# A change to a kernel

A Trainium2 kernel in raw Bass for eight cores. Each change is traced through the code before it is run; then its result is given, and at the end why.

## The inputs

From the reference program:

~~~python
D_MODEL = 2048
BATCH = 2
SEQ = 4096
DEPTH = 1
HEAD_DIM = 128
N_HEADS = D_MODEL // HEAD_DIM
N_MOBA_HEADS = N_HEADS // 2
N_FOX_HEADS = N_HEADS - N_MOBA_HEADS
W_MOBA = N_MOBA_HEADS * HEAD_DIM
W_FOX = N_FOX_HEADS * HEAD_DIM
IN_COLS = 3 * W_MOBA + 3 * W_FOX + N_FOX_HEADS
MOBA_BLOCK = 256
MOBA_TOPK = 3
MOBA_Q_CHUNK = 32
FOX_Q_BLOCK = 128
FOX_GATE_BIAS = 2.0
ROPE_THETA = 10000.0
N_MEM = 256
N_XATTN_HEADS = 4
XATTN_DIM = N_XATTN_HEADS * HEAD_DIM
D_FF = 5632
CONV_WIDTH = 3
RMS_EPS = 1e-6
NEG = -1e30
SCALE = 1.0 / math.sqrt(HEAD_DIM)
def setup_inputs(seed: int = 0) -> dict:
    key = jax.random.key(seed)
    ks = jax.random.split(key, 20)
    f32 = jnp.float32
    def nrm(k, shape, fan_in):
        return jax.random.normal(k, shape, f32) * (fan_in ** -0.5)
    def gain(k, shape):
        return 1.0 + 0.02 * jax.random.normal(k, shape, f32)
    return {
        "x": jax.random.normal(ks[0], (BATCH, SEQ, D_MODEL), f32),
        "mem": jax.random.normal(ks[1], (BATCH, N_MEM, D_MODEL), f32),
        "attn_norm_g": gain(ks[2], (DEPTH, D_MODEL)),
        "w_in": nrm(ks[3], (DEPTH, D_MODEL, IN_COLS), D_MODEL),
        "b_f": FOX_GATE_BIAS + 0.1 * jax.random.normal(ks[4], (DEPTH, N_FOX_HEADS), f32),
        "w_o": nrm(ks[5], (DEPTH, W_MOBA + W_FOX, D_MODEL), W_MOBA + W_FOX),
        "xattn_norm_g": gain(ks[6], (DEPTH, D_MODEL)),
        "mem_norm_g": gain(ks[7], (DEPTH, D_MODEL)),
        "w_cq": nrm(ks[8], (DEPTH, D_MODEL, XATTN_DIM), D_MODEL),
        "w_ckv": nrm(ks[9], (DEPTH, D_MODEL, 2 * XATTN_DIM), D_MODEL),
        "w_co": nrm(ks[10], (DEPTH, XATTN_DIM, D_MODEL), XATTN_DIM),
        "ffn_norm_g": gain(ks[11], (DEPTH, D_MODEL)),
        "w_up": nrm(ks[12], (DEPTH, D_MODEL, 2 * D_FF), D_MODEL),
        "conv_w": nrm(ks[13], (DEPTH, CONV_WIDTH, 2 * D_FF), CONV_WIDTH),
        "conv_b": 0.02 * jax.random.normal(ks[14], (DEPTH, 2 * D_FF), f32),
        "w_down": nrm(ks[15], (DEPTH, D_FF, D_MODEL), D_FF),
        "final_norm_g": gain(ks[16], (D_MODEL,)),
    }
~~~

## The kernel

This version passes the check below. Parts that the changes do not touch are left out, as marked.

~~~python
import numpy as np
import ml_dtypes
import concourse.bass as bass
import concourse.mybir as mybir
from concourse.bass_utils import run_bass_kernel_spmd
F32 = mybir.dt.float32
BF16 = mybir.dt.bfloat16
AF = mybir.ActivationFunctionType
ALU = mybir.AluOpType
AX = mybir.AxisListType
NPBF = ml_dtypes.bfloat16
D = 2048
KC = 16
NH = 16
SQ = 258
NQ = 4 * SQ
NX = 4 * 1026
SCALE = 1.0 / float(np.sqrt(128.0))
NEGM = -30000.0
DFF = 5632
NFC = 44
CW = 344
ORDER = [0, 8, 1, 2, 3] + list(range(9, 16)) + [4, 5, 6, 7]
MOBA = [h < 8 for h in ORDER]
MI = [sum(MOBA[:p]) for p in range(NH)]
FI = [p - MI[p] for p in range(NH)]
MAC = []
for _s in range(4):
    MAC += [(_s, 4 * _s)] + [(_s, b) for b in range(4 * _s + 4) if b != 4 * _s]
ENDS = [3, 11, 23, 39]
NM = 40
def _nfix(i):
    s, b = MAC[i]
    return int(b == 4 * s or b == 4 * s + 3 or b == 4 * s - 1)
FIXES = [sum(_nfix(k) for k in range(i)) for i in range(NM + 1)]
ROPE = [('K', 0), ('Q', 0), ('K', 1), ('K', 2), ('Q', 1), ('K', 3), ('K', 4), ('Q', 2), ('K', 5), ('K', 6), ('Q', 3), ('K', 7)]
SEQ = "K0 V0 Q0 K1 V1 K2 V2 Q1 K3 V3 K4 V4 Q2 K5 K6 V5 Q3 K7 V6 G0 V7 T0 T1".split()
MEM_A = 6
NT = 32
PRO = {NT + 3: ['T0', 'T1']}
for _g in range(8):
    PRO[4 * _g + 4] = ['K%d' % _g] + (['v%d' % (_g - 1)] if 1 <= _g < 7 else [])
    PRO[4 * _g + 5] = ['V%d' % _g] + (['G0'] if _g == 7 else [])
    PRO[4 * _g + 6] = ['z%d' % _g] + (['Q%d' % (_g // 2)] if _g % 2 == 0 else [])
    if _g < 6:
        PRO[4 * _g + 7] = ['k%d' % _g]
NPRO = NT + 4
ROPE_PRO = {r: next(n for n in PRO if kind + str(i) in PRO[n]) for r, (kind, i) in enumerate(ROPE)}
UNITS = [(int(u[0] in 'kv'), u[0].upper(), int(u[1])) for _n in sorted(PRO) for u in PRO[_n] if u[0] != 'z']
NU0 = len(UNITS)
STEPS = {1: {3: [('Q', 0, 2, None)], 5: [('Q', 1, 2, None)], 8: [('K', 6, 0, None)], 9: [('K', 6, 1, None)], 12: [('Q', 2, 2, None)],
             15: [('K', 7, 0, None)], 16: [('K', 7, 1, None)], 19: [('Q', 3, 2, None)],
             22: [('V', 6, 0, None)], 23: [('V', 6, 1, None)], 26: [('V', 7, 0, None)], 27: [('V', 7, 1, None)]}}
UNITS += [(1, kind, idx) for k in sorted(STEPS[1]) for kind, idx, half, pr in STEPS[1][k] if half]
for _p in range(2, NH):
    seq = [u for u in SEQ if MOBA[_p] or u[0] not in 'GT']
    if _p == MEM_A:
        seq = seq[:seq.index('V3')] + ['S0'] + seq[seq.index('V3'):]
    if MEM_A < _p <= MEM_A + 4:
        seq = seq + ['M%d' % (2 * (_p - MEM_A - 1)), 'M%d' % (2 * (_p - MEM_A - 1) + 1)]
    UNITS += [(_p, u[0], int(u[1])) for u in seq]
    step, at = 1, {}
    pend = None
    for u in seq:
        kind, idx = u[0], int(u[1])
        rope = MOBA[_p] and kind in 'KQ'
        if kind in 'KV':
            at.setdefault(step, []).append((kind, idx, 0, pend))
            at.setdefault(step + 1, []).append((kind, idx, 1, None))
            step += 2
            pend = ROPE.index((kind, idx)) if rope else None
        elif kind == 'Q':
            at.setdefault(step, []).append((kind, idx, 2, pend))
            step += 1
            pend = ROPE.index((kind, idx)) if rope else None
        elif kind == 'M':
            at.setdefault(38 + idx % 2, []).append((kind, idx, 2, None))
        else:
            at.setdefault(step if kind == 'T' else step - 1, []).append((kind, idx, 2, None))
    STEPS[_p] = at
UNO = {u: i for i, u in enumerate(UNITS)}
BANK, PREV = [], []
_last = {}
for _i, _u in enumerate(UNITS):
    b = (0, 1, 4, 5)[_i % 4] if _i < NU0 else (_i - NU0) % 2
    BANK.append(b)
    PREV.append(_last.get(b))
    _last[b] = _i
UDONE = lambda p, kind, idx: UNO[(p, kind, idx)] + 1
LASTU = [max(i for i, u in enumerate(UNITS) if u[0] == p) + 1 for p in range(NH)]
VS = [u for u in UNITS if u[1] == 'V']
VN = {u: i + 1 for i, u in enumerate(VS)}
KQ1 = [u[1:] for u in UNITS if u[0] == 1 and u[1] in 'KQ']
KQN = lambda p, kind, idx: 12 * FI[p] + (KQ1.index((kind, idx)) if p == 1 else ROPE.index((kind, idx))) + 1
XB = ['MABCNABC'[n % 8] for n in range(24)] + list('MBNCMSNM')
XPREV = [max([m for m in range(n) if XB[m] == XB[n]], default=None) for n in range(NT)]
XUSE = [XB[:n + 1].count(XB[n]) for n in range(NT)]
STG = [('w', 0, 0), ('w', 0, 2), ('p', 1, 0), ('p', 1, 2), ('w', 0, 1), ('x', 29, 0), ('w', 1, 1), ('w', 1, 0), ('w', 1, 2)]
for _p in range(NH - 2):
    if _p == MEM_A - 1:
        STG += [('s', 0, 0), ('s', 1, 0), ('n', 0, 0), ('n', 1, 0)]
    if MEM_A <= _p < MEM_A + 4:
        STG += [('m', 2 * (_p - MEM_A), 0), ('m', 2 * (_p - MEM_A) + 1, 0)]
    STG += [('w', _p + 2, 1), ('w', _p + 2, 0), ('w', _p + 2, 2)]
STGNO = {u: i for i, u in enumerate(STG)}
CASTNO = {u: sum(v[0] in 'wmp' for v in STG[:i]) + 1 for u, i in STGNO.items()}
NCAST = sum(v[0] in 'wmp' for v in STG)
def wfirst(p, kind, idx):
    if p == 1:
        return {('K', 0): ('p', 1, 0), ('V', 0): ('p', 1, 2), ('Q', 0): ('w', 1, 1), ('K', 6): ('w', 1, 0), ('V', 6): ('w', 1, 2)}.get((kind, idx))
    return ('w', p, 'KQV'.index(kind)) if idx == 0 else None
WS = [('o', c, 0) for c in range(16)] + [('q', h, 0) for h in range(4)] + [('c', k, 0) for k in range(4)]
WS += [('u', c, g) for c in range(NFC) for g in range(2)] + [('d', c, q) for c in range(16) for q in range(4)]
WSNO = {u: i for i, u in enumerate(WS)}
def _ws_eng(u):
    if u[0] == 'o':
        return 'pool' if u[1] < 3 else 'act'
    if u[0] == 'q':
        return 'act'
    if u[0] == 'c':
        return 'pool'
    if u[0] == 'u':
        return 'pool' if u[2] == 0 or u[1] < 2 else 'act'
    return 'pool' if u[2] % 2 == 0 else 'act'
WSENG = [_ws_eng(u) for u in WS]
WSVAL = [WSENG[:i + 1].count(WSENG[i]) for i in range(len(WS))]
YPOOL = [0, 1, 2, 3, 4]
YDVE = list(range(5, 16))
YORD = [5, 6, 0, 7, 8, 1, 9, 10, 2, 11, 12, 3, 13, 14, 4, 15]
RING2 = [('q', 0, h) for h in range(4)]
for _cg in range(3):
    for _h in range(4):
        if _cg < 2:
            RING2.append(('q', _cg + 1, _h))
        if _cg >= 1:
            RING2 += [('c', _cg - 1, 4 * _h + k) for k in range(4)]
RING2 += [('c', 2, c) for c in range(16)]
R2NO = {u: i for i, u in enumerate(RING2)}
def build_program():
    nc = bass.Bass("TRN2", target_bir_lowering=False, dynamic_dma_scratch_size=512)
    pe, act, dve, pool, sp = nc.tensor, nc.scalar, nc.vector, nc.gpsimd, nc.sync
    def din(name, shape, dt=F32):
        return nc.dram_tensor(name, list(shape), dt, kind="ExternalInput").ap()
    xo_d = din("xo", [4, 128, KC * 130]); xr_d = din("xr", [28, 128, KC * 128]); xh_d = din("xh", [4, 128, 4 * NQ])
    mem_d = din("memT", [2, 128, 8 * 256])
    gains_d = din("gains", [128, 5 * 16])
    wh_d = din("wh", [NH, 3, 128, KC * 128]); wz_d = din("wz", [128, KC * 8])
    wo_d = din("wo", [16, 128, KC * 128]); wcq_d = din("wcq", [4, 128, KC * 128]); wckv_d = din("wckv", [8, 128, KC * 128])
    wco_d = din("wco", [4, 128, D]); wup_d = din("wup", [NFC, 2, 128, KC * 128]); wdn_d = din("wdn", [16, 4, 128, 11 * 128])
    csk_d = din("csk", [8, 128, 1024]); csq_d = din("csq", [4, 128, 2 * SQ])
    convw_d = din("convw", [128, 88 * 3]); convb_d = din("convb", [128, 88]); bf_d = din("bfr", [128, 8])
    kbias_d = din("kbias", [128, 32]); halov_d = din("halov", [128, 1]); order_d = din("order4", [128, 128]); trif_d = din("trif", [128, 128])
    pastb_d = din("pastbias", [128, 144]); past01_d = din("past01", [128, 144], BF16); own01_d = din("own01", [128, 144], BF16)
    identb_d = din("identb", [128, 128], BF16); rperm_d = din("rperm", [128, 128], BF16); onesb_d = din("onesb", [128, 128], BF16)
    onesf_d = din("onesf", [128, 128]); triext_d = din("triext", [128, 130], BF16); hm_d = din("hm", [128, 4], BF16)
    esel_d = din("esel", [128, 16 * 128], BF16)
    y_d = nc.dram_tensor("y", [16, 128, 1024], F32, kind="ExternalOutput").ap()
    mixT_d = nc.dram_tensor("mixT_d", [NH, 128, NQ], BF16, kind="Internal").ap()
    hres_d = nc.dram_tensor("hres_d", [16, 128, NQ], F32, kind="Internal").ap()
# ... lines 160 to 168 left out
    s_yout = sem("y_out")
    s_wc, s_wpool, s_wact = sem("head_weights"), sem("w_by_pool"), sem("w_by_act")
    s_eps, s_sq, s_sum, s_ln, s_rs, s_xn, s_mem0 = (sem(n) for n in ("eps", "sq", "sumsq", "ln", "rstd", "xn", "masks_clear"))
    s_z, s_zb, s_ze, s_sp, s_cum, s_Tb, s_E, s_Es, s_C = (sem(n) for n in ("z", "zb", "zexp", "softplus", "cum_psum", "totals", "E_psum", "E", "C"))
# ... lines 173 to 186 left out
    def place(name, shape, dt, off=None):
        n = int(np.prod(shape[1:])) * (4 if dt == F32 else 2)
        if off is None:
            off = top[0]
            top[0] = (off + n + 31) // 32 * 32
        return nc.alloc_sbuf_tensor_at("sb_" + name, list(shape), dt, offset=off), off
    def new(name, shape, dt):
        return place(name, shape, dt)[0]
    def over(name, shape, dt, off):
        return place(name, shape, dt, off)[0]
# ... lines 197 to 239 left out
    kT, V, qT, maskT = [kT0, kT1], [V0_, V1_], [q0, q1], [m0, m1]
# ... lines 241 to 248 left out
    XCOL = {'A': 1540, 'B': 1668, 'C': 1796}
# ... lines 250 to 283 left out
    a3 = [aXg + 4096 * c for c in range(8)] + [aK1 + 4096 * c for c in range(4)] + [aQ, aQ + 4128, aCs, aCs + 4128]
    h3 = [over("h3_%d" % c, [128, 1024], F32, a3[c]) for c in range(16)]
    sq3 = [over("sq3_%d" % i, [128, 1024], F32, aX + 4096 * i) for i in range(2)]
    acc3 = over("acc3", [128, 1024], F32, aMisc)
    rstd3 = over("rstd3", [128, 1024], F32, aK2)
    pst = nc.alloc_psum_tensor("ps", [128, 8 * 512], F32)
    ps = pst[:].rearrange("p (b n) -> p b n", b=8)
    psb = pst[:].bitcast(BF16).rearrange("p (b n) -> p b n", b=8)
    gain = lambda k, c: gains[:, k, c:c + 1]
    G_ATTN, G_MEM, G_X, G_FFN, G_FIN = range(5)
    xcol = lambda n: (1026 * (n // 8) + (0 if n % 8 == 0 else 2 + 128 * (n % 8)), 130 if n % 8 == 0 else 128)
    kcol = lambda g: 1026 * (g // 2) + 2 + 512 * (g % 2)
    vcol = lambda kt: 1026 * (kt // 8) + 2 + 128 * (kt % 8)
    RN = lambda p, r: 12 * MI[p] + r
    def xtile(n, q):
        b, w = XB[n], xcol(n)[1]
        if b == 'N':
            return xtN[q][:]
        t = {'M': xtM, 'S': xtS}.get(b)
        return t[:, 8 * q:8 * q + 8, 0:w] if t is not None else xv[:, 8 * q:8 * q + 8, XCOL[b]:XCOL[b] + 128]
    def xt_in(e, n):
        if XB[n] == 'S':
            e.wait_ge(s_stg, 16 * (STGNO[('x', 29, 0)] + 1))
        else:
            e.wait_ge(s_xt['MABCN'.index(XB[n])], (32 if XB[n] == 'N' else 16) * XUSE[n])
    rope_n = lambda r: 512 if ROPE[r][0] == 'K' else SQ
    def bank_free(e, i):
        if PREV[i] is None:
            return
        p, kind, idx = UNITS[PREV[i]]
        if kind in 'KQ':
            if MOBA[p]:
                e.wait_ge(s_rot, RN(p, ROPE.index((kind, idx))) + 1)
            else:
                e.wait_ge(s_kq, KQN(p, kind, idx))
        elif kind == 'V':
            e.wait_ge(s_V, VN[(p, 'V', idx)])
        elif kind == 'G':
            e.wait_ge(s_gm, MI[p] + 1)
        elif kind == 'T':
            e.wait_ge(s_mT, 3 * MI[p] + (1 if idx == 0 else 3))
        elif kind == 'S':
            e.wait_ge(s_mln, 1)
        else:
            e.wait_ge(s_kv2, idx + 1)
    def ws_cast(e, u):
        w = WSNO[u]
        e.wait_ge(s_wpool if WSENG[w] == 'pool' else s_wact, WSVAL[w])
    def sp_x(n):
        b = XB[n]
        if XPREV[n] is not None:
            sp.wait_ge(s_xn, XPREV[n] + 1)
        if n % 8 == 0:
            sp.dma_start(out=xtM[:], in_=xo_d[n // 8].rearrange("p (k c) -> p k c", k=KC)).then_inc(s_xt[0], 16)
            return
        src = xr_d[7 * (n // 8) + n % 8 - 1].rearrange("p (k c) -> p k c", k=KC)
        if b == 'S':
            sp.wait_ge(s_wc, CASTNO[('w', 0, 1)])
            sp.dma_start(out=xtS[:], in_=src).then_inc(s_stg, 16)
        elif b == 'N':
            for q in range(2):
                sp.dma_start(out=xtN[q][:], in_=src[:, 8 * q:8 * q + 8, :]).then_inc(s_xt[4], 16)
        else:
            dst = xtM[:, :, 0:128] if b == 'M' else xv[:, :, XCOL[b]:XCOL[b] + 128]
            sp.dma_start(out=dst, in_=src).then_inc(s_xt['MABC'.index(b)], 16)
    def sp_stage(u):
        i = STGNO[u]
        if i:
            pk, pi, pj = STG[i - 1]
            if pk in 'wmp':
                sp.wait_ge(s_wc, CASTNO[STG[i - 1]])
            elif pk == 'x':
                sp.wait_ge(s_xn, pi + 1)
            elif pk == 's':
                sp.wait_ge(s_msq, pi + 1)
            else:
                sp.wait_ge(s_memn, pi + 1)
        kind, a, b = u
        src = wh_d[a, b] if kind in 'wp' else (wckv_d[a] if kind == 'm' else mem_d[a])
        sp.dma_start(out=stage[:], in_=src).then_inc(s_stg, 16)
    def sp_cs(p, r):
        R = RN(p, r)
        if R >= 2:
            sp.wait_ge(s_rope, R - 1)
        if p == 12 and r < 2:
            sp.wait_ge(s_unit, UDONE(MEM_A + 4, 'M', 7))
        kind, i = ROPE[r]
        if kind == 'K':
            sp.dma_start(out=cs[R % 2][:], in_=csk_d[i]).then_inc(s_cs[R % 2], 16)
        else:
            sp.dma_start(out=cs[R % 2][:, 0:2 * SQ], in_=csq_d[i]).then_inc(s_cs[R % 2], 16)
    def sp_mix(e):
        p, s = e // 4, e % 4
        sp.wait_ge(s_mix, e + 1)
        sp.dma_start(out=mixT_d[p, :, SQ * s:SQ * (s + 1)], in_=mixo[e % 2][:]).then_inc(s_mixout[e % 2], 16)
    def sp_ws(u):
        w = WSNO[u]
        kind, a, b = u
        if w >= 3:
            ws_cast(sp, WS[w - 3])
        elif w < 2:
            sp.wait_ge(s_pv, NM * 15)
        else:
            sp.wait_ge(s_wc, NCAST)
        n = 11 * 128 if kind == 'd' else 2048
        src = {'o': wo_d, 'q': wcq_d, 'c': wco_d}[kind][a] if kind in 'oqc' else (wup_d[a, b] if kind == 'u' else wdn_d[a, b])
        sp.dma_start(out=ws[w % 3][:, 0:n], in_=src).then_inc(s_ws[w % 3], 16)
    def sp_before():
        sp_x(0)
        for t_, d_ in [(identb, identb_d), (rperm, rperm_d), (onesb, onesb_d), (triext, triext_d), (hm, hm_d), (halov, halov_d), (onesf, onesf_d),
                       (gains, gains_d.rearrange("p (a b) -> p a b", a=5)), (trif, trif_d), (order4, order_d), (bfr, bf_d),
                       (wzf, wz_d.rearrange("p (a b) -> p a b", a=KC)), (kbias, kbias_d.rearrange("p (a b) -> p a b", a=4))]:
            sp.dma_start(out=t_[:], in_=d_).then_inc(s_const, 16)
        sp_x(1)
        sp_stage(('w', 0, 0))
        for n in range(2, NPRO):
            if n < NT:
                sp_x(n)
            if n == 3:
                sp_cs(0, 0)
                sp_cs(0, 1)
            if n in (4, 6, 7, 8):
                sp_stage(STG[(4, 6, 7, 8).index(n) + 1])
            if n == 12:
                sp.wait_ge(s_eps, 2)
                for t_, d_ in [(pastb, pastb_d), (past01, past01_d), (own01, own01_d)]:
                    sp.dma_start(out=t_[:], in_=d_).then_inc(s_const2, 16)
            for r in range(2, 12):
                if ROPE_PRO[r - 2] + 5 == n:
                    sp_cs(0, r)
        sp.wait_ge(s_xn, NT)
        sp.dma_start(out=esel[:], in_=esel_d).then_inc(s_esel, 16)
        for b in (1, 0, 2):
            sp_stage(('w', 1, b))
    def sp_heads():
        rope_end = {}
        for k, items in STEPS[2].items():
            for kind, i, half, pr in items:
                if pr is not None:
                    rope_end[pr] = k
        for p in range(NH - 1):
            a = p + 1
            for k in range(NM):
                if MOBA[a]:
                    for r in range(2, 12):
                        if rope_end[r - 2] + 1 == k:
                            sp_cs(a, r)
                if p == MEM_A - 1 and k in (1, 4, 8, 24):
                    sp_stage({1: ('s', 0, 0), 4: ('s', 1, 0), 8: ('n', 0, 0), 24: ('n', 1, 0)}[k])
                if MEM_A <= p < MEM_A + 4 and k in (2, 6):
                    sp_stage(('m', 2 * (p - MEM_A) + (k == 6), 0))
                if p + 2 < NH and k in (28 if p == MEM_A - 1 else 12, 32, 35):
                    sp_stage(('w', p + 2, {32: 0, 35: 2}[k] if k >= 32 else 1))
                if k in (7, 15, 27):
                    sp_mix(4 * p + (7, 15, 27).index(k))
                if k == 3 and p:
                    sp_mix(4 * p - 1)
                if k == 38 and a + 1 < NH and MOBA[a + 1]:
                    sp_cs(a + 1, 0)
                    sp_cs(a + 1, 1)
            if p == 10:
                sp.wait_ge(s_unit, UDONE(MEM_A + 4, 'M', 7))
                sp.dma_start(out=esel[:], in_=esel_d).then_inc(s_esel, 16)
        sp_mix(59)
        sp.wait_ge(s_unit, LASTU[15])
        for i in range(2):
            sp.wait_ge(s_mixout[i], 16 * 30)
        sp.dma_start(out=mixT[:, 0:15, :], in_=mixT_d[0:15].rearrange("h p n -> p h n")).then_inc(s_mixin, 16)
        for i in range(3):
            sp_ws(('o', i, 0))
            sp.dma_start(out=hT[:, 4 * i:4 * i + 4, :], in_=xh_d[i].rearrange("p (k c) -> p k c", k=4)).then_inc(s_hin[i], 16)
        sp.dma_start(out=hT[:, 12:16, :], in_=xh_d[3].rearrange("p (k c) -> p k c", k=4)).then_inc(s_hin[3], 16)
    def sp_after():
        for c in range(3, 16):
            sp_ws(('o', c, 0))
            if c == 4:
                sp.wait_ge(s_mix, 64)
                sp.dma_start(out=convw[:], in_=convw_d.rearrange("p (a b) -> p a b", b=3)).then_inc(s_conv, 16)
                sp.dma_start(out=convb[:], in_=convb_d).then_inc(s_conv, 16)
        for h in range(4):
# ... lines 464 to 466 left out
        for c in range(NFC):
            sp_ws(('u', c, 0))
            sp_ws(('u', c, 1))
            if 2 <= c < 10:
                for i in range(2 * (c - 2), 2 * (c - 2) + 2):
                    sp.wait_ge(s_h2, 33 + i)
                    sp.dma_start(out=hres_d[i], in_=hT[:, i, :]).then_inc(s_hout, 16)
        for q in range(4):
            sp_ws(('d', 0, q))
        sp.wait_ge(s_hout, 256)
        sp.wait_ge(s_u, 2 * NFC)
        sp.wait_ge(s_aT, 2 * NFC)
        for c in range(16):
            src = hres_d[c].rearrange("p (s n) -> p s n", s=4)[:, :, 2:SQ]
            sp.dma_start(out=h3[c][:].rearrange("p (s n) -> p s n", s=4), in_=src).then_inc(s_hback[c], 16)
            if c + 1 < 16:
                for q in range(4):
                    sp_ws(('d', c + 1, q))
        for half in range(2):
            for i, c in enumerate(YORD):
                if c in YPOOL:
                    sp.wait_ge(s_yp, len(YPOOL) * half + YPOOL.index(c) + 1)
                else:
                    sp.wait_ge(s_y, len(YDVE) * half + YDVE.index(c) + 1)
                sp.dma_start(out=y_d[c][:, 512 * half:512 * half + 512], in_=h3[c][:, 512 * half:512 * half + 512]).then_inc(s_yout, 16)
        sp.wait_ge(s_yout, 512)
    def pool_cast(u):
        kind, a, b = u
        pool.wait_ge(s_stg, 16 * (STGNO[u] + 1))
        if kind == 'p':
            pool.tensor_copy(out=wvp if b else wkp, in_=stage[:].rearrange("p (a b) -> p a b", a=KC)).then_inc(s_wc, 1)
        elif kind == 'w':
            if a:
                pool.wait_ge(s_unit, UDONE(a - 1, 'KQV'[b], (7, 3, 7)[b]))
            pool.tensor_copy(out=(wk, wq, wvv)[b][:].rearrange("p a b -> p (a b)"), in_=stage[:]).then_inc(s_wc, 1)
        else:
            if a < 2:
                pool.wait_ge(s_pv, NM * (MEM_A - 1))
            else:
                pool.wait_ge(s_unit, UDONE(MEM_A + a // 2, 'M', a - 2))
            pool.tensor_copy(out=wm[a % 2][:].rearrange("p a b -> p (a b)"), in_=stage[:]).then_inc(s_wc, 1)
    def pool_cos(p, r):
        R, n = RN(p, r), rope_n(r)
        pool.wait_ge(s_cs[R % 2], 16 * (R // 2 + 1))
        pool.wait_ge(s_kbf, R + 1)
        pool.tensor_tensor(out=cs[R % 2][:, 0:n], in0=kbf[R % 2][:, 0:n], in1=cs[R % 2][:, 0:n], op=ALU.mult).then_inc(s_cos, 1)
    def pool_ws(u, dst):
        w = WSNO[u]
        pool.wait_ge(s_ws[w % 3], 16 * (w // 3 + 1))
        pool.tensor_copy(out=dst, in_=ws[w % 3][:, 0:(11 * 128 if u[0] == 'd' else 2048)]).then_inc(s_wpool, 1)
    def flat(t):
        return t.rearrange("p a b -> p (a b)")
    def pool_before():
        pool.memset(tiny[:], 1e-30)
        pool.memset(epsc[:], 1e-6).then_inc(s_eps, 1)
        pool.wait_ge(s_const, 16 * 13)
        pool.tensor_copy(out=wzb[:], in_=wzf[:]).then_inc(s_eps, 1)
        for u in STG[0:5]:
            pool_cast(u)
        for n in range(NPRO):
            for u in PRO.get(n, []):
                if u[0] in 'KQ':
                    pool_cos(0, ROPE.index((u[0], int(u[1]))))
        pool.wait_ge(s_xn, NT)
        for i in range(2):
            pool.memset(maskT[i][:], 0.0).then_inc(s_mem0, 1)
        for b in (1, 0, 2):
            pool_cast(('w', 1, b))
    def pool_heads():
        for p in range(NH - 1):
            a = p + 1
            for k in range(NM):
                for kind, i, half, pr in STEPS[a].get(k, []):
                    if MOBA[a] and kind in 'KQ' and half:
                        pool_cos(a, ROPE.index((kind, i)))
                if MEM_A <= p < MEM_A + 4 and k in (6, 10):
                    pool_cast(('m', 2 * (p - MEM_A) + (k == 10), 0))
                if p + 2 < NH and k in (31, 34, 37):
                    pool_cast(('w', p + 2, {31: 1, 34: 0, 37: 2}[k]))
            if p == 10:
                pool.wait_ge(s_unit, UDONE(MEM_A + 4, 'M', 7))
                for i in range(2):
                    pool.memset(maskT[i][:], 0.0).then_inc(s_mclr, 1)
    def pool_after():
        for c in range(3):
            if c == 0:
                pool.wait_ge(s_unit, LASTU[15])
            pool_ws(('o', c, 0), flat(wob[c][:]))
        pool.wait_ge(s_pv, NM * 16)
        for c in range(16):
            pool.wait_ge(s_h1, c + 1)
            pool.tensor_scalar(out=xg[:, c, :], in0=hT[:, c, :], scalar1=gain(G_X, c), scalar2=None, op0=ALU.mult).then_inc(s_xg, 1)
            pool.wait_ge(s_sq1, c + 1)
            if c == 0:
                pool.tensor_copy(out=acc1[:], in_=sq1[0][:]).then_inc(s_acc, 1)
            else:
                pool.wait_ge(s_acc, c)
                pool.tensor_tensor(out=acc1[:], in0=acc1[:], in1=sq1[c % 2][:], op=ALU.add).then_inc(s_acc, 1)
        pool.wait_ge(s_wo, 16)
        for k in range(4):
            pool_ws(('c', k, 0), wco[:, k, :])
        for cg in range(3):
            for c in range(16):
                if c == 0:
                    pool.wait_ge(s_r2, R2NO[('q', cg, 3)] + 1)
                pool.wait_ge(s_h2, 16 * cg + c + 1)
                pool.tensor_scalar(out=xg[:, c, CW * cg:CW * (cg + 1)], in0=hT[:, c, CW * cg:CW * (cg + 1)], scalar1=gain(G_FFN, c), scalar2=None, op0=ALU.mult).then_inc(s_xg2, 1)
            if cg < 2:
                pool.wait_ge(s_acc, 16)
                pool_ws(('u', cg, 0), flat(wg[cg][:]))
                pool_ws(('u', cg, 1), flat(wu[cg][:]))
        for c in range(2, NFC):
            pool.wait_ge(s_u, 2 * (c - 1))
            pool_ws(('u', c, 0), flat(wg[c % 2][:]))
        for c in range(16):
            for q in (0, 2):
                if c == 1:
                    pool.wait_ge(s_u, 2 * NFC)
# ... lines 585 to 597 left out
    def pool_acc3(c):
        pool.wait_ge(s_sq3, c + 1)
        if c == 0:
            pool.tensor_copy(out=acc3[:], in_=sq3[0][:]).then_inc(s_acc3, 1)
        else:
            pool.wait_ge(s_acc3, c)
            pool.tensor_tensor(out=acc3[:], in0=acc3[:], in1=sq3[c % 2][:], op=ALU.add).then_inc(s_acc3, 1)
    def pe_perm(p, r):
        R, n = RN(p, r), rope_n(r)
        i = UNO[(p,) + ROPE[r]]
        pe.wait_ge(s_kbf, R + 1)
        pe.matmul(ps[:, BANK[i], 0:n], lhsT=rperm[:], rhs=kbf[R % 2][:, 0:n], start=True, stop=True).then_inc(s_perm, 1)
    def pe_rows(p, kind, idx, lo, hi):
        i = UNO[(p, kind, idx)]
        w, c0, n = (wkp if p == 1 and idx < 6 else wk, kcol(idx), 512) if kind == 'K' else (wq, 1026 * idx, SQ)
        for kc in range(lo, hi):
            ins = pe.matmul(ps[:, BANK[i], 0:n], lhsT=w[:, kc, :], rhs=xnT[:, kc, c0:c0 + n], start=(kc == 0), stop=(kc == KC - 1))
        if hi == KC:
            ins.then_inc(s_unit, 1)
    def pe_vtiles(p, idx, lo, hi):
        i = UNO[(p, 'V', idx)]
        w = wvp if p == 1 and idx < 6 else wvv
        for t in range(lo, hi):
            c0 = vcol(4 * idx + t)
            for kc in range(KC):
                ins = pe.matmul(ps[:, BANK[i], 128 * t:128 * t + 128], lhsT=xnT[:, kc, c0:c0 + 128], rhs=w[:, kc, :], start=(kc == 0), stop=(kc == KC - 1))
        if hi == 4:
            ins.then_inc(s_unit, 1)
    def pe_gate(p):
        i = UNO[(p, 'G', 0)]
        bank_free(pe, i)
        pe.wait_ge(s_ksumb, 8 * (MI[p] + 1))
        pe.wait_ge(s_rope, 12 * (MI[p] + 1))
        for t in range(9):
            c0 = min(128 * t, NQ - 128)
            ins = pe.matmul(ps[:, BANK[i], 16 * t:16 * t + 16], lhsT=qT[p % 2][:, c0:c0 + 128], rhs=ksumb[:], start=True, stop=True)
        ins.then_inc(s_unit, 1)
    def pe_maskT(p, idx):
        i = UNO[(p, 'T', idx)]
        bank_free(pe, i)
        pe.wait_ge(s_maskv, MI[p] + 1)
        for t in range(4 * idx, 4 + 5 * idx):
            ins = pe.transpose(out=psb[0:32, BANK[i], 128 * (t - 4 * idx):128 * (t - 4 * idx) + 128], in_=maskv[:, t, :], identity=identb[:])
        ins.then_inc(s_unit, 1)
    def pe_memsum():
        i = UNO[(MEM_A, 'S', 0)]
        bank_free(pe, i)
        pe.wait_ge(s_msq, 2)
        for kc in range(KC):
            ins = pe.matmul(ps[:, BANK[i], 0:256], lhsT=onesb[:], rhs=memn[:, kc, :], start=(kc == 0), stop=(kc == KC - 1))
        ins.then_inc(s_unit, 1)
    def pe_mem(p, m):
        i = UNO[(p, 'M', m)]
        bank_free(pe, i)
        pe.wait_ge(s_wc, CASTNO[('m', m, 0)])
        pe.wait_ge(s_memn, 2)
        if m < 4:
# ... lines 655 to 661 left out
    def pe_piece(p, kind, idx, half, pr):
        if kind in 'KQV':
            if half != 1:
                bank_free(pe, UNO[(p, kind, idx)])
                if wfirst(p, kind, idx):
                    pe.wait_ge(s_wc, CASTNO[wfirst(p, kind, idx)])
            if half == 1:
                if kind == 'K':
# ... lines 670 to 717 left out
    def pe_pv(n):
# ... lines 719 to 731 left out
        P = Pb[n % 3]
# ... lines 733 to 736 left out
    def pe_denom(e):
        pe.wait_ge(s_dh, e + 1)
        pe.wait_ge(s_dsb, e)
        pe.matmul(ps[:, 7, 0:SQ], lhsT=onesf[:], rhs=dh[:], start=True, stop=True).then_inc(s_D, 1)
    def pe_before():
        pe.wait_ge(s_const, 16 * 13)
        for n in range(NPRO):
            if n < NT:
# ... lines 745 to 747 left out
                for q in range(2):
# ... lines 749 to 751 left out
                    ins.then_inc(s_sum, 1)
            for u in PRO.get(n - 1, []):
                if u[0] in 'KQ':
                    pe_perm(0, ROPE.index((u[0], int(u[1]))))
            for u in PRO.get(n, []):
                a, kind, i = int(u[0] in 'kv'), u[0].upper() if u[0] in 'kv' else u[0], int(u[1])
                if kind == 'K':
# ... lines 759 to 769 left out
                elif kind == 'V':
                    bank_free(pe, UNO[(a, 'V', i)])
                    if i == 0:
                        pe.wait_ge(s_wc, CASTNO[wfirst(a, 'V', 0)])
                    pe_vtiles(a, i, 0, 4)
                else:
                    pe_piece(0, kind, i, 2, None)
    def pe_decay():
        pe.wait_ge(s_sp, 1)
        pe.matmul(ps[:, 6, 0:256], lhsT=trif[:], rhs=flat(spz[:]), start=True, stop=True)
        for a in range(2):
            ins = pe.matmul(ps[:, 7, 128 * a:128 * a + 128], lhsT=flat(spz[:, 4 * a:4 * a + 4, :]), rhs=onesf[:], start=True, stop=True)
        ins.then_inc(s_cum, 1)
        pe.wait_ge(s_Tb, 1)
        for a in range(2):
            ins = pe.matmul(ps[:, 6, 256 + 128 * a:384 + 128 * a], lhsT=Tb[:, a, :], rhs=order4[:], start=True, stop=True)
        ins.then_inc(s_E, 1)
    def pe_heads():
# ... lines 788 to 791 left out
        for p in range(NH):
            for k in range(NM):
# ... lines 794 to 796 left out
                if p + 1 < NH:
                    for kind, i, half, pr in STEPS[p + 1].get(k, []):
                        pe_piece(p + 1, kind, i, half, pr)
                if n >= 2 and (n - 2) % NM in ENDS:
                    pe_denom(4 * ((n - 2) // NM) + ENDS.index((n - 2) % NM))
                if n:
                    pe_pv(n - 1)
        pe_pv(NM * NH - 1)
        pe_denom(63)
    def pe_q2(cg, h):
        v = R2NO[('q', cg, h)]
        if v >= 2:
            pe_ring2_free(v - 2)
        if cg == 0:
            ws_cast(pe, ('q', h, 0))
        for kc in range(KC):
            if v == 0:
                pe.wait_ge(s_xg, kc + 1)
            ins = pe.matmul(ps[:, 6 + v % 2, 0:CW], lhsT=wcq[:, h, kc, :], rhs=xg[:, kc, CW * cg:CW * (cg + 1)], start=(kc == 0), stop=(kc == KC - 1))
        ins.then_inc(s_r2, 1)
    def pe_ring2_free(v):
        kind, cg, i = RING2[v]
        if kind == 'q':
            pe.wait_ge(s_q2, 4 * cg + i + 1)
        else:
            pe.wait_ge(s_h2, 16 * cg + i + 1)
    def pe_co(cg, c):
        v = R2NO[('c', cg, c)]
        pe_ring2_free(v - 2)
        if c == 0:
            pe.wait_ge(s_o2n, 4 * cg + 4)
            if cg == 0:
                ws_cast(pe, ('c', 3, 0))
        for k in range(4):
            ins = pe.matmul(ps[:, 6 + v % 2, 0:CW], lhsT=wco[:, k, 128 * c:128 * c + 128], rhs=o2T[:, k, CW * cg:CW * (cg + 1)], start=(k == 0), stop=(k == 3))
        ins.then_inc(s_r2, 1)
    def pe_sum2(cg, c):
        pe.wait_ge(s_sqb, 16 * cg + c + 1)
        if c == 0 and cg == 2:
            pe.wait_ge(s_ln2, 1)
        pe.matmul(ps[:, 2 + cg % 2, 0:CW], lhsT=onesb[:], rhs=sqb[(16 * cg + c) % 4][:], start=(c == 0), stop=(c == 15)).then_inc(s_sum2, 1)
# ... lines 838 to 954 left out
    def pe_sum3(half, src, k):
        if k:
            pe.wait_ge(s_sq3, 14 + 2 * half + k)
        ins = pe.matmul(ps[:, 2 + half, :], lhsT=onesf[:], rhs=src[:, 512 * half:512 * half + 512], start=(k == 0), stop=(k == 2))
        if k == 2:
            ins.then_inc(s_sum3, 1)
    def act_kq(p, kind, idx):
        i = UNO[(p, kind, idx)]
        r = ROPE.index((kind, idx))
        n = 512 if kind == 'K' else SQ
        act.wait_ge(s_unit, i + 1)
        if MOBA[p]:
            R = RN(p, r)
# ... lines 968 to 974 left out
    def act_v(p, idx):
        i = UNO[(p, 'V', idx)]
        act.wait_ge(s_unit, i + 1)
        act.activation(out=flat(V[p % 2][:, 4 * idx:4 * idx + 4, :]), in_=ps[:, BANK[i], :], func=AF.Copy).then_inc(s_V, 1)
    def act_mem(p, m):
        i = UNO[(p, 'M', m)]
        act.wait_ge(s_unit, i + 1)
        if m < 4:
            act.activation(out=K2T[:, m, :], in_=ps[:, BANK[i], 0:256], func=AF.Copy).then_inc(s_kv2, 1)
        else:
            act.activation(out=V2[:, :, 128 * (m - 4):128 * (m - 3)], in_=ps[:, BANK[i], 0:256].rearrange("p (a b) -> p a b", a=2), func=AF.Copy).then_inc(s_kv2, 1)
# ... lines 986 to 1005 left out
    def act_osb(e):
        act.wait_ge(s_pv, NM * (e // 4) + ENDS[e % 4] + 1)
        if e:
            act.wait_ge(s_mix, e)
        act.activation(out=osb[:], in_=ps[:, 6, 0:SQ], func=AF.Copy).then_inc(s_osb, 1)
    def act_recip(e):
        act.wait_ge(s_D, e + 1)
        act.wait_ge(s_mix, e)
        act.activation(out=dsb[:], in_=ps[:, 7, 0:SQ], func=AF.Ln, bias=tiny[:]).then_inc(s_dsb, 1)
        act.wait_ge(s_dsb, e + 1)
        act.activation(out=dsb[:], in_=dsb[:], func=AF.Exp, scale=-1.0).then_inc(s_rec, 1)
    def act_square(n, q):
        w = xcol(n)[1]
        xt_in(act, n)
        if n:
            act.wait_ge(s_sum, 2 * n + q - 1)
        act.activation(out=sq[q][:, :, 0:w], in_=xtile(n, q), func=AF.Square).then_inc(s_sq, 1)
    def act_gain(n):
        w = xcol(n)[1]
        if n == 0:
            act.wait_ge(s_const, 16 * 13)
        act.wait_ge(s_sq, 2 * n + 1)
        for kc in range(4):
            ins = act.activation(out=xtile(n, 0)[:, kc, :], in_=xtile(n, 0)[:, kc, :], func=AF.Copy, scale=gain(G_ATTN, kc))
        ins.then_inc(s_xgain, 1)
    def act_rstd(n):
        w = xcol(n)[1]
        act.wait_ge(s_sum, 2 * n + 2)
        if n >= 2:
            act.wait_ge(s_xn, n - 1)
        act.activation(out=rs[n % 2][:, 0:w], in_=ps[:, 2 + n % 2, 0:w], func=AF.Ln, scale=1.0 / D, bias=epsc[:]).then_inc(s_ln, 1)
        act.wait_ge(s_ln, n + 1)
        act.activation(out=rs[n % 2][:, 0:w], in_=rs[n % 2][:, 0:w], func=AF.Exp, scale=-0.5).then_inc(s_rs, 1)
    def act_before():
        act.wait_ge(s_eps, 1)
        for n in range(NPRO + 1):
            if n < NT:
                act_square(n, 0)
                act_square(n, 1)
            for u in PRO.get(n - 1, []):
                if u[0] in 'KQ':
                    act_kq(0, u[0], int(u[1]))
# ... lines 1048 to 1054 left out
    def act_decay():
        act.wait_ge(s_zb, 1)
        act.activation(out=spz[:], in_=spz[:], func=AF.Exp, scale=-1.0).then_inc(s_ze, 1)
        act.wait_ge(s_ze, 1)
        act.activation(out=spz[:], in_=spz[:], func=AF.Ln, bias=1.0).then_inc(s_sp, 1)
    def act_heads():
        act_decay()
        act_exp(0)
        for p in range(NH):
            for k in range(NM):
# ... lines 1065 to 1067 left out
                if p + 1 < NH:
                    a = p + 1
                    for kind, i, half, pr in STEPS[a].get(k, []):
                        if kind in 'KQ' and half:
                            act_kq(a, kind, i)
# ... lines 1073 to 1086 left out
                if n >= 2 and (n - 2) % NM in ENDS:
                    act_recip(4 * ((n - 2) // NM) + ENDS.index((n - 2) % NM))
                if n and (n - 1) % NM in ENDS:
                    act_osb(4 * ((n - 1) // NM) + ENDS.index((n - 1) % NM))
        act_osb(63)
        act_recip(63)
    def act_ws(u, dst):
        w = WSNO[u]
        act.wait_ge(s_ws[w % 3], 16 * (w // 3 + 1))
        act.activation(out=dst, in_=ws[w % 3][:, 0:(11 * 128 if u[0] == 'd' else 2048)], func=AF.Copy).then_inc(s_wact, 1)
    def act_co(cg, c):
        m = 16 * cg + c
        act.wait_ge(s_h2, m + 1)
        if m >= 4:
            act.wait_ge(s_sum2, m - 3)
        act.activation(out=sqb[m % 4][:], in_=hT[:, c, CW * cg:CW * (cg + 1)], func=AF.Square).then_inc(s_sqb, 1)
    def act_rstd2(cg):
        act.wait_ge(s_sum2, 16 * (cg + 1))
        act.activation(out=rstd2[:, CW * cg:CW * (cg + 1)], in_=ps[:, 2 + cg % 2, 0:CW], func=AF.Ln, scale=1.0 / D, bias=epsc[:]).then_inc(s_ln2, 1)
        act.wait_ge(s_ln2, cg + 1)
        act.activation(out=rstd2[:, CW * cg:CW * (cg + 1)], in_=rstd2[:, CW * cg:CW * (cg + 1)], func=AF.Exp, scale=-0.5).then_inc(s_rs2, 1)
# ... lines 1108 to 1186 left out
    def act_rstd3(half):
        cols = rstd3[:, 512 * half:512 * half + 512]
        act.wait_ge(s_sum3, half + 1)
        act.activation(out=cols, in_=ps[:, 2 + half, :], func=AF.Ln, scale=1.0 / D, bias=epsc[:]).then_inc(s_ln3, 1)
        act.wait_ge(s_ln3, half + 1)
        act.activation(out=cols, in_=cols, func=AF.Exp, scale=-0.5).then_inc(s_rs3, 1)
    def dve_rope(p, r):
        dve_rot(p, r)
        dve_ropesum(p, r)
        dve_ksum(p, r)
    def dve_rot(p, r):
        R, n = RN(p, r), rope_n(r)
        kind, idx = ROPE[r]
        i = UNO[(p, kind, idx)]
        c = cs[R % 2]
        dve.wait_ge(s_perm, R + 1)
        dve.wait_ge(s_cs[R % 2], 16 * (R // 2 + 1))
        dve.tensor_tensor(out=c[:, n:2 * n], in0=ps[:, BANK[i], 0:n], in1=c[:, n:2 * n], op=ALU.mult).then_inc(s_rot, 1)
    def rope_dst(p, r):
        kind, idx = ROPE[r]
        return kT[p % 2][:, 512 * idx:512 * idx + 512] if kind == 'K' else qT[p % 2][:, SQ * idx:SQ * (idx + 1)]
    def dve_ropesum(p, r):
        R, n = RN(p, r), rope_n(r)
        c = cs[R % 2]
        dve.wait_ge(s_cos, R + 1)
        dve.wait_ge(s_rot, R + 1)
        dve.tensor_tensor(out=rope_dst(p, r), in0=c[:, 0:n], in1=c[:, n:2 * n], op=ALU.add).then_inc(s_rope, 1)
    def dve_ksum(p, r):
        kind, idx = ROPE[r]
        if kind == 'K':
            dve.wait_ge(s_rope, RN(p, r) + 1)
            with nc.allow_low_precision("block sums feed a bf16 matmul"):
                dve.tensor_reduce(out=ksumb[:, 2 * idx:2 * idx + 2], in_=rope_dst(p, r).rearrange("p (b k) -> p b k", k=256), axis=AX.X, op=ALU.add).then_inc(s_ksumb, 1)
# ... lines 1220 to 1237 left out
    def dve_maskT(p, idx):
        i = UNO[(p, 'T', idx)]
        m = maskT[p % 2]
        dve.wait_ge(s_unit, i + 1)
        if p == 0:
            dve.wait_ge(s_mem0, 2)
        if p == 12:
            dve.wait_ge(s_mclr, 2)
        dve.tensor_copy(out=m[0:32, 512 * idx:512 * idx + 512], in_=psb[0:32, BANK[i], 0:512]).then_inc(s_mT, 1)
        if idx:
            dve.tensor_copy(out=m[0:32, 1024:NQ], in_=psb[0:32, BANK[i], 632:640]).then_inc(s_mT, 1)
    def dve_fix(n):
        p, i = n // NM, n % NM
        s, blk = MAC[i]
        P = Pb[n % 3]
# ... lines 1253 to 1267 left out
    def dve_fb(p):
        f = FI[p]
        b = fb[p % 2]
        if p > 1:
            dve.wait_ge(s_P, NM * (p - 1))
        dve.wait_ge(s_C, 3)
        for s in range(4):
            dve.tensor_scalar(out=b[:, 32 * s:32 * s + 8 * s + 8], in0=Cc[:, f, 0:8 * s + 8], scalar1=eref[:, f, s:s + 1], scalar2=None, op0=ALU.subtract).then_inc(s_fb, 1)
        dve.wait_ge(s_fb, 5 * f + 4)
        diag = b[:].rearrange("p (s q) -> p s q", q=40)[:, :, 0:8]
        dve.tensor_tensor(out=diag, in0=diag, in1=kbias[:], op=ALU.add).then_inc(s_fb, 1)
    def dve_dadd(n):
        P = Pb[n % 3]
# ... lines 1281 to 1292 left out
        if i in ENDS:
            e = 4 * (n // NM) + ENDS.index(i)
            dve.wait_ge(s_da, n + 1)
            if e:
                dve.wait_ge(s_D, e)
            dve.tensor_tensor(out=dh[:], in0=dacc[:, 0, :], in1=dacc[:, 1, :], op=ALU.add).then_inc(s_dh, 1)
    def dve_slot(e):
        p, s = e // 4, e % 4
        dve.wait_ge(s_rec, e + 1)
        dve.wait_ge(s_osb, e + 1)
        if 2 <= e < 62:
            dve.wait_ge(s_mixout[e % 2], 16 * (e // 2))
        dve.tensor_tensor(out=mixo[e % 2][:] if p < 15 else mixT[:, 15, SQ * s:SQ * (s + 1)], in0=osb[:], in1=dsb[:], op=ALU.mult).then_inc(s_mix, 1)
    def dve_norm(n):
        c0, w = xcol(n)
        dve.wait_ge(s_rs, n + 1)
        if n == 30:
            dve.wait_ge(s_unit, UDONE(1, 'V', 5))
        if n >= 24:
            dve.wait_ge(s_xn, n)
        for kc in range(4, KC):
            dve.scalar_tensor_tensor(out=xnT[:, kc, c0:c0 + w], in0=xtile(n, kc // 8)[:, kc % 8, :], scalar=gain(G_ATTN, kc), in1=rs[n % 2][:, 0:w], op0=ALU.mult, op1=ALU.mult)
        dve.wait_ge(s_xgain, n + 1)
        dve.tensor_tensor(out=xnT[:, 0:4, c0:c0 + w], in0=xtile(n, 0)[:, 0:4, :], in1=rs[n % 2][:, 0:w].unsqueeze(1).to_broadcast([128, 4, w]), op=ALU.mult).then_inc(s_xn, 1)
    def dve_before():
        dve.wait_ge(s_const, 16 * 13)
        dve.memset(maskv[:], 0.0)
        for n in range(1, NPRO + 1):
            if n <= NT:
                dve_norm(n - 1)
            for u in PRO.get(n - 1, []):
                if u[0] in 'KQ':
                    dve_rope(0, ROPE.index((u[0], int(u[1]))))
            if n == NT + 2:
                dve_choose(0)
# ... lines 1328 to 1341 left out
    def dve_heads():
        rope_at = {pr: k for k, items in STEPS[2].items() for kind, i, half, pr in items if pr is not None}
        dve_fix(0)
        for p in range(NH):
            for k in range(NM):
# ... lines 1347 to 1350 left out
                if p + 1 < NH:
# ... lines 1352 to 1357 left out
                    for r in range(11):
                        if MOBA[a] and rope_at[r] + 1 == k:
                            dve_ropesum(a, r)
                    for kind, i, half, pr in STEPS[a].get(k, []):
                        if pr == 11:
                            dve_rope(a, pr)
# ... lines 1364 to 1376 left out
                if n >= 3 and (n - 3) % NM in ENDS:
                    dve_slot(4 * ((n - 3) // NM) + ENDS.index((n - 3) % NM))
        dve_slot(63)
    def dve_q2(cg, h):
        v = R2NO[('q', cg, h)]
        dve.wait_ge(s_r2, v + 1)
        dve.wait_ge(s_rs1, 1)
        dve.tensor_tensor(out=q2T[:, h, CW * cg:CW * (cg + 1)], in0=ps[:, 6 + v % 2, 0:CW], in1=rstd1[:, CW * cg:CW * (cg + 1)], op=ALU.mult).then_inc(s_q2, 1)
    def dve_co(cg, c):
        v = R2NO[('c', cg, c)]
        dve.wait_ge(s_r2, v + 1)
        hs = hT[:, c, CW * cg:CW * (cg + 1)]
        dve.tensor_tensor(out=hs, in0=ps[:, 6 + v % 2, 0:CW], in1=hs, op=ALU.add).then_inc(s_h2, 1)
# ... lines 1390 to 1413 left out
    def dve_gate(it):
        c, pr = it // 2, it % 2
        dve.wait_ge(s_sg, it + 1)
        dve.wait_ge(s_tap0, 2 * it + 2)
        if it == 32:
            dve.wait_ge(s_hout, 256)
        dve.tensor_tensor(out=aT_slot[c][:, 512 * pr:512 * pr + 512].rearrange("p (a b) -> p a b", a=2), in0=sg[it % 2][:], in1=ygu[it % 2][1][:], op=ALU.mult).then_inc(s_aT, 1)
# ... lines 1421 to 1454 left out
    def dve_y(half):
        dve.wait_ge(s_rs3, half + 1)
        dve.wait_ge(s_sq3, 16 + 2 * half)
        for c in YDVE:
            hs = h3[c][:, 512 * half:512 * half + 512]
            dve.scalar_tensor_tensor(out=hs, in0=hs, scalar=gain(G_FIN, c), in1=rstd3[:, 512 * half:512 * half + 512], op0=ALU.mult, op1=ALU.mult).then_inc(s_y, 1)
# ... lines 1461 to 1466 left out
_CACHE = {}
def _rope_tables(pos):
    half = 64
    inv = (np.float32(10000.0) ** (-(np.arange(half, dtype=np.float32)) / np.float32(half))).astype(np.float32)
    ang = (pos.astype(np.float32)[None, :] * inv[:, None]).astype(np.float32)
    c = np.cos(ang).astype(np.float32)
    s = np.sin(ang).astype(np.float32)
    return np.concatenate([c, c], axis=0), np.concatenate([-s, s], axis=0)
def _parts(a, n):
    return np.ascontiguousarray(a.reshape(n, 128, -1).transpose(1, 0, 2).reshape(128, -1))
def _core_inputs(j, xb, shared):
# ... lines 1478 to 1504 left out
    kb = np.tile(np.repeat((1.0 - valid) * NEGM, 2), 4)
# ... lines 1506 to 1522 left out
    rep = lambda a: np.ascontiguousarray(np.tile(np.asarray(a, np.float32).reshape(1, -1), (128, 1)))
# ... lines 1524 to 1528 left out
def kernel(x, mem, attn_norm_g, w_in, b_f, w_o, xattn_norm_g, mem_norm_g, w_cq, w_ckv, w_co, ffn_norm_g,
# ... lines 1530 to 1550 left out
    shared = {
# ... lines 1552 to 1560 left out
        "bfr": np.ascontiguousarray(np.tile(f(b_f).reshape(1, 8), (128, 1))),
# ... lines 1562 to 1586 left out
~~~

## The check

Each version is built for the chip and then run in the instruction-level simulator with its race detector on. The run must end, and the outputs must be finite and agree with the reference within bounds. A version can fail by a data race, a semaphore race, a deadlock, NaN or inf, wrong values, a read of memory that it has not written, or a refusal by the build. The simulator fills memory that was never written with NaN and refuses most reads of bytes that still belong to an earlier tile.

## Change 1, to the kernel above

~~~diff
--- before.py
+++ after.py
@@ -39,11 +39,10 @@
 NT = 32
 PRO = {NT + 3: ['T0', 'T1']}
 for _g in range(8):
-    PRO[4 * _g + 4] = ['K%d' % _g] + (['v%d' % (_g - 1)] if 1 <= _g < 7 else [])
-    PRO[4 * _g + 5] = ['V%d' % _g] + (['G0'] if _g == 7 else [])
-    PRO[4 * _g + 6] = ['z%d' % _g] + (['Q%d' % (_g // 2)] if _g % 2 == 0 else [])
-    if _g < 6:
-        PRO[4 * _g + 7] = ['k%d' % _g]
+    PRO[4 * _g + 4] = ['K%d' % _g] + (['k5'] if _g == 6 else [])
+    PRO[4 * _g + 5] = ['V%d' % _g] + (['G0'] if _g == 7 else []) + (['v5'] if _g == 6 else [])
+    PRO[4 * _g + 6] = ['z%d' % _g] + (['k%d' % (_g - 1)] if 1 <= _g < 6 else [])
+    PRO[4 * _g + 7] = PRO.get(4 * _g + 7, []) + (['Q%d' % (_g // 2)] if _g % 2 == 0 else []) + (['v%d' % (_g - 1)] if 1 <= _g < 6 else [])
 NPRO = NT + 4
 ROPE_PRO = {r: next(n for n in PRO if kind + str(i) in PRO[n]) for r, (kind, i) in enumerate(ROPE)}
 UNITS = [(int(u[0] in 'kv'), u[0].upper(), int(u[1])) for _n in sorted(PRO) for u in PRO[_n] if u[0] != 'z']
@@ -95,7 +94,7 @@
 XB = ['MABCNABC'[n % 8] for n in range(24)] + list('MBNCMSNM')
 XPREV = [max([m for m in range(n) if XB[m] == XB[n]], default=None) for n in range(NT)]
 XUSE = [XB[:n + 1].count(XB[n]) for n in range(NT)]
-STG = [('w', 0, 0), ('w', 0, 2), ('p', 1, 0), ('p', 1, 2), ('w', 0, 1), ('x', 29, 0), ('w', 1, 1), ('w', 1, 0), ('w', 1, 2)]
+STG = [('w', 0, 0), ('w', 0, 2), ('w', 0, 1), ('p', 1, 0), ('p', 1, 2), ('x', 29, 0), ('w', 1, 1), ('w', 1, 0), ('w', 1, 2)]
 for _p in range(NH - 2):
     if _p == MEM_A - 1:
         STG += [('s', 0, 0), ('s', 1, 0), ('n', 0, 0), ('n', 1, 0)]
@@ -338,7 +337,7 @@
             return
         src = xr_d[7 * (n // 8) + n % 8 - 1].rearrange("p (k c) -> p k c", k=KC)
         if b == 'S':
-            sp.wait_ge(s_wc, CASTNO[('w', 0, 1)])
+            sp.wait_ge(s_wc, CASTNO[('p', 1, 2)])
             sp.dma_start(out=xtS[:], in_=src).then_inc(s_stg, 16)
         elif b == 'N':
             for q in range(2):
@@ -402,8 +401,8 @@
             if n == 3:
                 sp_cs(0, 0)
                 sp_cs(0, 1)
-            if n in (4, 6, 7, 8):
-                sp_stage(STG[(4, 6, 7, 8).index(n) + 1])
+            if n in (4, 6, 8, 9):
+                sp_stage(STG[(4, 6, 8, 9).index(n) + 1])
             if n == 12:
                 sp.wait_ge(s_eps, 2)
                 for t_, d_ in [(pastb, pastb_d), (past01, past01_d), (own01, own01_d)]:
~~~

### Trace

1. The diff, hunk by hunk.
 - The `PRO` table moves `Q` from `4g+6` to `4g+7`, `k(g-1)` to `4g+6`, `v(g-1)` to `4g+7`, and `k5`, `v5` to 28 and 29. It touches `UNITS`, `BANK`, `PREV`, `ROPE_PRO`, and hence `s_unit`, `s_V`, `s_kq` and PSUM banks 0, 1, 4, 5.
 - `STG` moves `('w', 0, 1)` ahead of the two `'p'` casts. It touches `STGNO`, `CASTNO`, `s_stg`, `s_wc` and the `stage` buffer.
 - `sp_x` for tile 29 now waits for the cast of `('p', 1, 2)`, on `s_wc`, before overwriting `xtS`.
 - `sp_before` stages `STG[1..4]` at n = 4, 6, 8, 9 instead of 4, 6, 7, 8.

2. The new table by hand. 4: K0; 5: V0; 6: z0; 7: Q0; 8: K1; 9: V1; 10: z1, k0; 11: v0; 12: K2; 13: V2; 14: z2, k1; 15: Q1, v1. A middle trip: 20: K4; 21: V4; 22: z4, k3; 23: Q2, v3. The end: 28: K6, k5; 29: V6, v5; 30: z6; 31: Q3; 32: K7; 33: V7, G0; 34: z7; 35: T0, T1. For g = 7 the line `PRO.get(4 * _g + 7, [])` keeps T0 and T1. The unit set is still 8+8+4+6+6+3 = 35, so `NU0` is unchanged.

3. Does the rope order still match `ROPE`? `ROPE_PRO` becomes 4, 7, 8, 12, 15, 16, 20, 23, 24, 28, 31, 32 for r = 0..11. It rises, in the order K0, Q0, K1, K2, Q1, K3, K4, Q2, K5, K6, Q3, K7, so the R counts on `s_perm`, `s_cos` and `s_rope` still climb in issue order. Closed by `if ROPE_PRO[r - 2] + 5 == n`, which gives n = 9, 12, 13, 17, 20, 21, 25, 28, 29, 33, all below `NPRO` = 36.

4. PSUM banks. Unit indices: K0 0, V0 1, Q0 2, K1 3, V1 4, k0 5, v0 6, K2 7, and so on to K6 25, k5 26, V6 27, v5 28, Q3 29, K7 30, V7 31, G0 32, T0 33, T1 34. Can a unit reuse a bank whose permutation is not yet issued? The predecessor is four units back. At most two PSUM units share an iteration, so the predecessor lies in an earlier iteration, and `for u in PRO.get(n - 1, [])` with `pe_perm` precedes the units of n. T1 waits for K7 by `s_rot`, T0 for Q3, G0 for v5 by `s_V`. The last users of the four banks are G0, T0, T1 and V7, as before, so the entry to the head loop sees the same banks. The K and z lines of `pe_before` are left out and are not judged.

5. The wait of `dve_norm(30)`: `dve.wait_ge(s_unit, UDONE(1, 'V', 5))` is 29 now. k5 (index 26) and v5 (28) are both inside that count. Do they need tile 30? v5 is issued in PE iteration 29 and reads columns of tiles 20 to 23. `dve_norm(30)` is in Vector iteration 31, so that wait alone makes no cycle.

6. Cast numbers. `CASTNO`: w00 1, w02 2, w01 3, p10 4, p12 5. Every consumer takes its value through `CASTNO`, except `sp_ws`, which waits for the total `NCAST`, and the reordering leaves that unchanged. Tile 29 waits for 5, the last of the five casts, so the overwrite of `xtS` follows the last earlier read of `stage`. `sp_stage(('w', 1, 1))` has predecessor `('x', 29, 0)` and waits for `s_xn` ≥ 30. This closes by `sp.wait_ge(s_wc, CASTNO[('p', 1, 2)])`.

7. Staging times against the pool queue. The pool runs `for u in STG[0:5]: pool_cast(u)` before any `pool_cos`. Its fifth cast, p12, waits `s_stg` ≥ 16 * (4 + 1) = 80. The `s_stg` increments before tile 29 come from w00 (after `sp_x(1)`), w02 (n=4), w01 (n=6), p10 (n=8) and p12 (n=9). So 80 is reached only after the SP queue has issued p12 in iteration 9. Question: can SP arrive there without a `pool_cos`?

8. SP, trip by trip. Each iteration calls `sp_x(n)` first and `sp_stage` after it. `XB` for 0..9 is M, A, B, C, N, A, B, C, M, A.
 - n = 5: predecessor 1, waits `s_xn` ≥ 2.
 - n = 6: predecessor 2, waits 3; then w01 waits `s_wc` ≥ 2.
 - n = 7: predecessor 3, waits 4.
 - n = 8: predecessor 0, waits 1; then p10 waits `s_wc` ≥ 3.
 - n = 9: predecessor 5, so `sp.wait_ge(s_xn, XPREV[n] + 1)` waits for 6; only afterwards comes p12, with `s_wc` ≥ 4.
 Hence p12 needs `s_xn` = 6, that is, the end of `dve_norm(5)`.

9. Vector queue. The loop `for n in range(1, NPRO + 1)` runs `dve_norm(n - 1)`, then `dve_rope` for the K and Q of `PRO[n - 1]`.
 - n = 5: `dve_norm(4)` brings `s_xn` to 5. `PRO[4]` holds K0, so `dve_rope(0, 0)` follows.
 - `dve_rot` waits for `s_perm` ≥ 1, which the tensor engine can supply.
 - `dve_ropesum` then has `dve.wait_ge(s_cos, R + 1)`, so `s_cos` ≥ 1.
 - n = 6 would start with `dve_norm(5)`, which gives `s_xn` = 6.
 The Vector queue stands at `s_cos` ≥ 1 with `s_xn` = 5. The Trainium skill's page on PSUM states that the VectorE and GpSimdE queues are strict FIFO, and the wait stands in program order ahead of `dve_norm(5)`.

10. The first increment of `s_cos` is `pool_cos(0, 0)`, behind the p12 cast. The cycle is: Vector waits `s_cos` 1 → pool is held in `pool_cast(('p', 1, 2))` on `s_stg` 80 → SP must issue p12 but is held in `sp_x(9)` on `s_xn` 6 → Vector must run `dve_norm(5)`, behind its `s_cos` wait.

11. Does another path raise any of the three? `s_xn` is incremented at the end of `dve_norm`, once per tile. `s_stg` beyond 64 comes from p12, or from tile 29, which is later in the same SP queue. `s_cos` comes from `pool_cos`, and the printed `pool_before` calls it only after the five casts. With the former times the last staging came in n = 8, where the highest tile wait passed was `s_xn` ≥ 4; that is reached before K0's rope. So the cycle comes from moving the last staging past `sp_x(9)`. It does not depend on timing.

12. Other suspects. `sp_cs(0, 2)` at n = 9 waits `s_rope` ≥ 1, but stands after the staging, so it adds no earlier stall. Of the left-out `act_before` lines, none can raise `s_stg` or free the SP queue, which is printed whole.

13. Weighing. The unit order, banks, cast numbers and tile 29 overwrite close. The staging of p12 at n = 9 closes a ring of SP, pool and Vector early in the prologue, on every schedule, before any output is written. The forecast is a hang.

Verdict before the run: it deadlocks (chance of passing: 3 in 100).

### Result

The version deadlocked.

~~~text
DeadlockException: Deadlock detected!
simulate(): machine quiescent with 5 timeline(s) still parked — deadlock:
  Core 0: SP waits for DVE, DVE waits for PL, PL waits for SP.
  Core 0: SP is stuck at I-252 (EventSemaphore, just before kernel.py:347): xn (Sem147) is 5 and must be >= 6. DVE I-35440 (TensorTensor, kernel.py:1315) would add 1, but comes 19 instructions after I-35421, where DVE is stuck; 26 more instructions would add to it.
  Core 0: DVE is stuck at I-35421 (EventSemaphore, just before kernel.py:1212): cos_part (Sem161) is 0 and must be >= 1. PL I-1231 (TensorTensor, kernel.py:511) would add 1, but comes 4 instructions after I-1227, where PL is stuck; 95 more instructions would add to it.
  Core 0: PL is stuck at I-1227 (EventSemaphore, just before kernel.py:496): stage_in (Sem116) is 64 and must be >= 80. SP I-255 (DMACopy, kernel.py:362) would add 16, but comes 3 instructions after I-252, where SP is stuck; 58 more instructions would add to it.
  Core 0: ACT is stuck at I-29367 (EventSemaphore, just before kernel.py:1035): xn (Sem147) is 5 and must be >= 6. DVE I-35440 (TensorTensor, kernel.py:1315) would add 1, but comes 19 instructions after I-35421, where DVE is stuck; 26 more instructions would add to it.
  Core 0: PE is stuck at I-2487 (EventSemaphore, just before kernel.py:750): sq (Sem143) is 16 and must be >= 17. ACT I-29373 (Activation, kernel.py:1021) would add 1, but comes 6 instructions after I-29367, where ACT is stuck; 47 more instructions would add to it.
~~~

## Trying a fix

Step 10 found this ring. SP at xn 5 of 6 is `sp_x(9)`, DVE at cos_part 0 of 1 is K0's `dve_ropesum`, PL at stage_in 64 of 80 is the cast of `('p', 1, 2)`. The staging time 9 is the fault; the reordered `STG` can keep the former times.

~~~diff
--- before.py
+++ after.py
@@ -402,6 +402,6 @@
                 sp_cs(0, 0)
                 sp_cs(0, 1)
-            if n in (4, 6, 8, 9):
-                sp_stage(STG[(4, 6, 8, 9).index(n) + 1])
+            if n in (4, 6, 7, 8):
+                sp_stage(STG[(4, 6, 7, 8).index(n) + 1])
             if n == 12:
                 sp.wait_ge(s_eps, 2)
~~~

The fifth staging now follows `sp_x(8)`, and the highest tile wait before it is `s_xn` 4, reached before K0's rope. Pool then gets its 80 and goes on to `pool_cos`. The later `sp_cs` times also close: each awaited rope and tile precedes the rope that needs the table. The moved units rest partly on left-out lines of `pe_before` and `act_before`, where a second fault could have stayed hidden; that risk is moderate. Chance of passing: 86 in 100.

The patched version passed the check.

The run confirms that the ring is gone and that the left-out lines hide no second failure in this check; the patched version was not run on a chip. The patch cures the fault and adds no wait. It gives up the change's later times for the last two stagings and keeps the `STG` order. Issuing the fifth staging in trip 9 ahead of `sp_x(9)` would also do by the printed waits; no run tested that.

## Why change 1 failed

None of the first five staging DMAs may stand behind a tile wait whose release lies behind a `pool_cos`, since `pool_before` runs the five casts that read them first. The rule comes from the code's waits. Before the change the fifth staging followed `sp_x(8)`, past a highest wait of 4. The Trainium skill's PSUM page makes Vector and GpSimd queues strict FIFO; that a chip would hang too is an inference (not run), which also takes SP's queue as in order.

The trace in hindsight. The forecast was right, by the real cause. Steps 7 to 10 decided it, and the message confirms them.

Step 11 is too narrow in "`s_stg` beyond 64 comes from p12, or from tile 29": `sp_stage` raises it for all later stagings too, and the message counts 58 more after p12's. All are later in the SP queue, so the ring stands.

Step 12 overstates in "the SP queue, which is printed whole": lines of `sp_after` are left out. Its claim about `act_before` rested on unseen lines; the message, which shows ACT parked, supports it here.

The patched version keeps the new unit order, banks, cast numbers and tile 29 wait, so those closures held in the simulator. It puts the staging times back, so the times 8 and 9 are not shown to be sound by its pass.

To carry over. When a staging DMA is moved later in a load loop, list the waits it now stands behind on its issuing queue, and check that none needs, directly or through another engine, work queued behind the instruction that consumes the staged data.
